# RMS-normed RG-LRU and pooling mixer with gated convolutional FFN block

A Trainium2 kernel in Tile, and a series of changes to it. Each change is traced through the code, then its result is given.

The kernel keeps activations as `[P, S]` tiles with channels on partitions. Weights stream as chunks of eight 128×128 blocks: `load` brings a chunk in by DMA and splits it into `hi` and `lo` in four slots each, and `mm` issues three TensorE matmuls per block. The start phase accumulates seven `w_in` output blocks in PSUM while the rows of `x` arrive, then `row_rstd` forms `rstd1` and `evac` scales each bank with it. The listed jobs follow: projections, RG-LRU heads with two scans, window pooling, the gated merge, the FFN in two halves and the final norm. Tile derives the semaphores from reads and writes, and the `bufs` of each tag limit how many tiles are live.

## The reference

~~~python
import jax, jax.numpy as jnp
from jax import lax
import numpy as np
D_MODEL = 1024
BATCH = 1
SEQ = 512
DEPTH = 1
LRU_WIDTH = D_MODEL * 5 // 4
LRU_HEADS = 10
LRU_HEAD_DIM = LRU_WIDTH // LRU_HEADS
LRU_C = 8.0
LRU_CONV = 4
POOL_WIDTH = D_MODEL
POOL_WINDOWS = (2, 4, 8, 16)
POOL_GROUPS = len(POOL_WINDOWS)
POOL_GROUP_DIM = POOL_WIDTH // POOL_GROUPS
N_BRANCHES = 2
IN_WIDTH = LRU_WIDTH + POOL_WIDTH + N_BRANCHES * D_MODEL
D_FF = D_MODEL * 11 // 4
FFN_CONV = 3
RMS_EPS = 1e-6
kernel_name = "hybrid_rglru_pool_gated_merge_block"
def rms_norm(x, g):
    x32 = x.astype(jnp.float32)
    y = x32 * lax.rsqrt(jnp.mean(x32 * x32, axis=-1, keepdims=True) + RMS_EPS)
    return (y * g.astype(jnp.float32)).astype(x.dtype)
def depthwise_conv(x, w, b, left):
    k_width = w.shape[0]
    s = x.shape[1]
    xp = jnp.pad(x, ((0, 0), (left, k_width - 1 - left), (0, 0)))
    y = b
    for k in range(k_width):
        y = y + w[k] * xp[:, k:k + s]
    return y
def block_diag(x, w, b):
    bsz, s, _ = x.shape
    h, i, j = w.shape
    y = jnp.einsum('bshi,hij->bshj', x.reshape(bsz, s, h, i), w)
    return y.reshape(bsz, s, h * j) + b
def _lin_combine(left, right):
    a_l, b_l = left
    a_r, b_r = right
    return a_l * a_r, a_r * b_l + b_r
def rglru_direction(xc, wa, ba, wx, bx, lam, reverse):
    x32 = xc.astype(jnp.float32)
    r = jax.nn.sigmoid(block_diag(xc, wa, ba).astype(jnp.float32))
    i = jax.nn.sigmoid(block_diag(xc, wx, bx).astype(jnp.float32))
    log_a = -LRU_C * r * jax.nn.softplus(-lam.astype(jnp.float32))
    a = jnp.exp(log_a)
    b_in = jnp.sqrt(-jnp.expm1(2.0 * log_a)) * (i * x32)
    _, h = lax.associative_scan(_lin_combine, (a, b_in), axis=1, reverse=reverse)
    return h
def multiscale_pool(u):
    bsz, s, width = u.shape
    u32 = u.astype(jnp.float32)
    csum = jnp.concatenate([jnp.zeros((bsz, 1, width), jnp.float32),
                            jnp.cumsum(u32, axis=1)], axis=1)
    t = jnp.arange(s)
    outs = []
    for g, w in enumerate(POOL_WINDOWS):
        sl = slice(g * POOL_GROUP_DIM, (g + 1) * POOL_GROUP_DIM)
        cg = csum[..., sl]
        lo = jnp.clip(t - w // 2, 0, s - 1)
        hi = jnp.clip(t + w // 2 - 1, 0, s - 1)
        win_sum = jnp.take(cg, hi + 1, axis=1) - jnp.take(cg, lo, axis=1)
        count = (hi - lo + 1).astype(jnp.float32)[None, :, None]
        outs.append(win_sum / count - u32[..., sl])
    return jnp.concatenate(outs, axis=-1).astype(u.dtype)
def setup_inputs(seed: int = 0) -> dict:
    key = jax.random.key(seed)
    ks = jax.random.split(key, 32)
    f32 = jnp.float32
    L = DEPTH
    def nrm(k, shape, scale):
        return jax.random.normal(k, shape, f32) * scale
    def gain(k, shape):
        return 1.0 + 0.05 * jax.random.normal(k, shape, f32)
    def lru_lambda(k):
        u = jax.random.uniform(k, (L, LRU_WIDTH), f32, 0.9, 0.999)
        s = u ** (1.0 / LRU_C)
        return jnp.log(s) - jnp.log1p(-s)
    return {
        "x": jax.random.normal(ks[0], (BATCH, SEQ, D_MODEL), f32),
        "g_mix": gain(ks[1], (L, D_MODEL)),
        "w_in": nrm(ks[2], (L, D_MODEL, IN_WIDTH), D_MODEL ** -0.5),
        "b_gate": nrm(ks[3], (L, N_BRANCHES * D_MODEL), 0.01),
        "conv_a_w": nrm(ks[4], (L, LRU_CONV, LRU_WIDTH), LRU_CONV ** -0.5),
        "conv_a_b": nrm(ks[5], (L, LRU_WIDTH), 0.01),
        "wa_f": nrm(ks[6], (L, LRU_HEADS, LRU_HEAD_DIM, LRU_HEAD_DIM), LRU_HEAD_DIM ** -0.5),
        "ba_f": nrm(ks[7], (L, LRU_WIDTH), 0.01),
        "wx_f": nrm(ks[8], (L, LRU_HEADS, LRU_HEAD_DIM, LRU_HEAD_DIM), LRU_HEAD_DIM ** -0.5),
        "bx_f": nrm(ks[9], (L, LRU_WIDTH), 0.01),
        "lam_f": lru_lambda(ks[10]),
        "wa_b": nrm(ks[11], (L, LRU_HEADS, LRU_HEAD_DIM, LRU_HEAD_DIM), LRU_HEAD_DIM ** -0.5),
        "ba_b": nrm(ks[12], (L, LRU_WIDTH), 0.01),
        "wx_b": nrm(ks[13], (L, LRU_HEADS, LRU_HEAD_DIM, LRU_HEAD_DIM), LRU_HEAD_DIM ** -0.5),
        "bx_b": nrm(ks[14], (L, LRU_WIDTH), 0.01),
        "lam_b": lru_lambda(ks[15]),
        "w_pool": nrm(ks[16], (L, POOL_GROUPS, POOL_GROUP_DIM, POOL_GROUP_DIM), POOL_GROUP_DIM ** -0.5),
        "b_pool": nrm(ks[17], (L, POOL_WIDTH), 0.01),
        "pool_scale": gain(ks[18], (L, POOL_WIDTH)),
        "p_a": nrm(ks[19], (L, LRU_WIDTH, D_MODEL), LRU_WIDTH ** -0.5),
        "p_b": nrm(ks[20], (L, POOL_WIDTH, D_MODEL), POOL_WIDTH ** -0.5),
        "w_out": nrm(ks[21], (L, D_MODEL, D_MODEL), D_MODEL ** -0.5),
        "g_ffn": gain(ks[22], (L, D_MODEL)),
        "w_up": nrm(ks[23], (L, D_MODEL, 2 * D_FF), D_MODEL ** -0.5),
        "conv_f_w": nrm(ks[24], (L, FFN_CONV, 2 * D_FF), FFN_CONV ** -0.5),
        "conv_f_b": nrm(ks[25], (L, 2 * D_FF), 0.01),
        "w_down": nrm(ks[26], (L, D_FF, D_MODEL), D_FF ** -0.5),
        "g_final": gain(ks[27], (D_MODEL,)),
    }
def reference(x, g_mix, w_in, b_gate, conv_a_w, conv_a_b, wa_f, ba_f, wx_f, bx_f, lam_f,
              wa_b, ba_b, wx_b, bx_b, lam_b, w_pool, b_pool, pool_scale, p_a, p_b, w_out,
              g_ffn, w_up, conv_f_w, conv_f_b, w_down, g_final):
    for l in range(DEPTH):
        h = rms_norm(x, g_mix[l])
        proj = h @ w_in[l]
        u_a = proj[..., :LRU_WIDTH]
        u_b = proj[..., LRU_WIDTH:LRU_WIDTH + POOL_WIDTH]
        gate_logits = proj[..., LRU_WIDTH + POOL_WIDTH:] + b_gate[l]
        xa = depthwise_conv(u_a, conv_a_w[l], conv_a_b[l], LRU_CONV // 2)
        h_fwd = rglru_direction(xa, wa_f[l], ba_f[l], wx_f[l], bx_f[l], lam_f[l], False)
        h_bwd = rglru_direction(xa, wa_b[l], ba_b[l], wx_b[l], bx_b[l], lam_b[l], True)
        y_a = (h_fwd + h_bwd).astype(x.dtype) @ p_a[l]
        pooled = multiscale_pool(u_b)
        y_b = (block_diag(pooled, w_pool[l], b_pool[l]) * pool_scale[l]) @ p_b[l]
        gates = jax.nn.sigmoid(gate_logits.astype(jnp.float32)).astype(x.dtype)
        merged = gates[..., :D_MODEL] * y_a + gates[..., D_MODEL:] * y_b
        x = x + merged @ w_out[l]
        h = rms_norm(x, g_ffn[l])
        up = depthwise_conv(h @ w_up[l], conv_f_w[l], conv_f_b[l], FFN_CONV // 2)
        act = jax.nn.gelu(up[..., :D_FF], approximate=True) * up[..., D_FF:]
        x = x + act @ w_down[l]
    return rms_norm(x, g_final)
_drawn_inputs = setup_inputs
def setup_inputs(seed=0):
    import zlib
    import numpy as np
    out = dict(_drawn_inputs(seed))
    spreads = {}
    factors = {'b_gate': 24.698,
     'ba_f': 64.0,
     'bx_f': 51.981,
     'ba_b': 64.0,
     'bx_b': 53.661,
     'b_pool': 8.0,
     'conv_f_b': 7.939}
    for name, (base, spread) in spreads.items():
        noise = np.random.default_rng([zlib.crc32(name.encode()), seed]).standard_normal(out[name].shape)
        drawn = base * np.exp(spread * noise) if base else spread * noise
        out[name] = __import__('jax').numpy.asarray(drawn.astype(out[name].dtype))
    for name, factor in factors.items():
        out[name] = (out[name] * factor).astype(out[name].dtype)
    return out
~~~

## The kernel

This version passes the check below.

~~~python
from contextlib import ExitStack
import numpy as np
import concourse.bass as bass
import concourse.tile as tile
from concourse import mybir
from concourse._compat import with_exitstack
F32 = mybir.dt.float32
F32R = mybir.dt.float32r
AF = mybir.ActivationFunctionType
ALU = mybir.AluOpType
P = 128
S = 512
D = 1024
KD = D // P
NH = 10
NF = 22
NF1 = 11
EPS = 1e-6
WINDOWS = (2, 4, 8, 16)
UNITS = 8
NST = 7
M_UB = 10
M_GA = 18
M_GB = 26
COLS = {}
_n = 0
for _name, _w in (
    ("g_mix", 8), ("b_gate", 16), ("conv_a_w", 40), ("conv_a_b", 10),
    ("ba_f", 10), ("bx_f", 10), ("ba_b", 10), ("bx_b", 10), ("lam_f", 10), ("lam_b", 10),
    ("b_pool", 8), ("pool_scale", 8), ("g_ffn", 8), ("conv_f_w", 132), ("conv_f_b", 44),
    ("g_final", 8), ("edge", 26),
):
    COLS[_name] = _n
    _n += _w
NCOLS = _n
def make_jobs():
    jobs = [("start",)]
    fill = [("proj", M) for M in range(NST, M_UB)]
    for g in range(4):
        fill += [("proj", M_UB + 2 * g), ("proj", M_UB + 2 * g + 1)]
    fill += [("proj", M_GB + m) for m in range(8)]
    fill += [("proj", M_GA + m) for m in range(8)]
    fill += [("pool", g) for g in range(4)]
    fill += [("pb", m) for m in range(8)]
    at = {1: 0, 4: 1, 7: 2, 10: 3, 14: 4, 18: 5, 21: 6, 24: 7, 27: 8, 33: 9}
    for n, f in enumerate(fill):
        if n in at:
            jobs.append(("head", at[n]))
        jobs.append(f)
    jobs += [("pa",), ("wout",), ("up2",)]
    for c in range(2, NF):
        jobs.append(("up", c))
        if c == NF1 + 1:
            jobs += [("down1", m) for m in range(8)]
    jobs += [("down2a",)] + [("down2", m) for m in range(2, 6)] + [("down2z",)]
    return jobs
def job_units(job):
    n = job[0]
    if n == "start":
        return [("w_in", k, m) for k in range(KD) for m in range(NST)]
    if n == "proj":
        return [("w_in", k, job[1]) for k in range(KD)]
    if n == "head":
        return [(w, job[1]) for w in ("wa_f", "wx_f", "wa_b", "wx_b")]
    if n == "pool":
        return [("w_pool", job[1], k, m) for m in range(2) for k in range(2)]
    if n == "pb":
        return [("p_b", k, job[1]) for k in range(KD)]
    if n == "pa":
        return [("p_a", k, m) for k in range(6) for m in range(8)] + [
            ("p_a", k, m) for m in range(8) for k in range(6, NH)
        ]
    if n == "wout":
        return [("w_out", k, m) for k in range(4) for m in range(8)] + [
            ("w_out", k, m) for m in range(8) for k in range(4, 8)
        ]
    if n == "up2":
        return [("w_up", k, m) for k in range(KD) for m in (0, NF, 1, NF + 1)]
    if n == "up":
        return [("w_up", k, m) for m in (job[1], NF + job[1]) for k in range(KD)]
    if n == "down1":
        return [("w_down", k, job[1]) for k in range(NF1)]
    if n == "down2a":
        return [("w_down", k, m) for k in range(NF1, NF) for m in (0, 1)]
    if n == "down2":
        return [("w_down", k, job[1]) for k in range(NF1, NF)]
    if n == "down2z":
        return [("w_down", k, m) for m in (6, 7) for k in range(NF1, NF)]
    raise ValueError(n)
JOBS = make_jobs()
ORDER = [u for j in JOBS for u in job_units(j)]
POS = {u: i for i, u in enumerate(ORDER)}
NCHUNK = len(ORDER) // UNITS
assert len(ORDER) == NCHUNK * UNITS and len(POS) == len(ORDER)
@with_exitstack
def block_kernel(ctx: ExitStack, tc: tile.TileContext, xT, wts, cst, outT):
    nc = tc.nc
    cp = ctx.enter_context(tc.tile_pool(name="cp", bufs=1))
    wp = ctx.enter_context(tc.tile_pool(name="wp", bufs=1))
    up = ctx.enter_context(tc.tile_pool(name="up", bufs=1))
    lp = ctx.enter_context(tc.tile_pool(name="lp", bufs=1))
    pp = ctx.enter_context(tc.tile_pool(name="pp", bufs=1))
    psp = ctx.enter_context(tc.tile_pool(name="psp", bufs=8, space=bass.MemoryType.PSUM))
    seq = [0]
    def T(dt=F32, name="t"):
        seq[0] += 1
        return up.tile([P, S], dt, tag="T", name=f"{name}_{seq[0]}", bufs=59)
    def W(name="w"):
        seq[0] += 1
        return lp.tile([P, 2, S], F32, tag="W", name=f"{name}_{seq[0]}", bufs=6)
    def PS(name="ps"):
        seq[0] += 1
        return psp.tile([P, S], F32, tag="ps", name=f"{name}_{seq[0]}", bufs=8)
    consts = cp.tile([P, NCOLS], F32, name="consts")
    ones = cp.tile([P, P], F32, name="ones")
    rstd1 = cp.tile([P, S], F32, tag="rstd", name="rstd1", bufs=1)
    eps = cp.tile([P, 1], F32, name="eps")
    warm = cp.tile([P, S], mybir.dt.bfloat16, name="warm")
    def col(name, i):
        c = COLS[name] + i
        return consts[:, c : c + 1]
    nc.vector.memset(warm, 0.0)
    nc.gpsimd.memset(ones, 1.0)
    nc.gpsimd.memset(eps, EPS)
    raws, his, los = {}, {}, {}
    def load(c, parts=1):
        raw = wp.tile([P, UNITS * P], F32, tag="raw", name=f"raw_{c}", bufs=4)
        hi = wp.tile([P, UNITS * P], F32R, tag="hi", name=f"hi_{c}", bufs=4)
        lo = wp.tile([P, UNITS * P], F32R, tag="lo", name=f"lo_{c}", bufs=4)
        n = UNITS * P // parts
        for i in range(parts):
            s = slice(i * n, (i + 1) * n)
            nc.sync.dma_start(raw[:, s], wts[c][:, s])
            nc.scalar.activation(hi[:, s], raw[:, s], AF.Copy)
            nc.vector.tensor_tensor(lo[:, s], raw[:, s], hi[:, s], op=ALU.subtract)
        his[c], los[c] = hi, lo
    AHEAD = 3
    loaded = [0]
    def need(c):
        while loaded[0] < min(NCHUNK, c + 1 + (AHEAD if c >= NST else 0)):
            load(loaded[0], 2 if loaded[0] == 0 else 1)
            loaded[0] += 1
    def unit(u):
        c, i = divmod(POS[u], UNITS)
        need(c)
        s = slice(i * P, (i + 1) * P)
        return his[c][:, s], los[c][:, s]
    def mm(ps, u, x, start, stop, cols=slice(0, S)):
        wh, wl = unit(u)
        xh, xl = x[0][:, cols], x[1][:, cols]
        o = ps[:, cols]
        nc.tensor.matmul(o, wh, xh, start=start, stop=False)
        nc.tensor.matmul(o, wh, xl, start=False, stop=False)
        nc.tensor.matmul(o, wl, xh, start=False, stop=stop)
    def split(t, name, g=None):
        hi, lo = T(F32R, name + "h"), T(F32R, name + "l")
        if g is None:
            nc.scalar.activation(hi, t, AF.Copy)
            nc.vector.tensor_tensor(lo, t, hi, op=ALU.subtract)
        else:
            nc.scalar.activation(hi, t, AF.Copy, scale=g)
            nc.vector.scalar_tensor_tensor(
                lo, in0=t, scalar=g, in1=hi.bitcast(F32), op0=ALU.mult, op1=ALU.subtract
            )
        return hi, lo
    def row_rstd(ssq, rstd):
        ps = PS("ssq")
        nc.tensor.matmul(ps, ones, ssq, start=True, stop=True)
        std = T(F32, "std")
        nc.scalar.activation(std, ps, AF.Sqrt, scale=1.0 / D, bias=eps)
        nc.vector.reciprocal(rstd, std)
    nc.scalar.dma_start(consts, cst)
    wps = PS("warm")
    for _ in range(8):
        nc.tensor.matmul(wps, warm[:, 0:P], warm, start=True, stop=True)
    xs = []
    banks = [None] * 8
    ssq = T(F32, "ssq")
    for k in range(KD):
        xt = T(F32, "xt")
        nc.scalar.dma_start(xt, xT[k])
        need(min(k, NST - 1))
        xs.append(split(xt, "x", col("g_mix", k)))
        sq = ssq if k == 0 else T(F32, "sq")
        nc.scalar.activation(sq, xt, AF.Square)
        if k:
            nc.gpsimd.tensor_tensor(ssq, ssq, sq, op=ALU.add)
        for m in range(NST):
            if k == 0:
                banks[m] = PS(f"st{m}")
            mm(banks[m], ("w_in", k, m), xs[k], k == 0, k == KD - 1)
    row_rstd(ssq, rstd1)
    c4 = cp.tile([P, 20], F32, name="c4")
    c8n = cp.tile([P, 20], F32, name="c8n")
    bps = cp.tile([P, 8], F32, name="bps")
    lam = consts[:, COLS["lam_f"] : COLS["lam_f"] + 20]
    tmp = [cp.tile([P, 20], F32, name=f"tmp{i}") for i in range(5)]
    ab, ee, zz, z2, acc = tmp
    nc.vector.tensor_scalar(ab, lam, -1.0, None, op0=ALU.mult)
    nc.vector.tensor_tensor(ab, ab, lam, op=ALU.max)
    nc.scalar.activation(ee, ab, AF.Exp, scale=-1.0)
    nc.vector.tensor_scalar(zz, ee, 2.0, None, op0=ALU.add)
    nc.vector.reciprocal(zz, zz)
    nc.vector.tensor_tensor(zz, zz, ee, op=ALU.mult)
    nc.vector.tensor_tensor(z2, zz, zz, op=ALU.mult)
    nc.vector.memset(acc, 1.0 / 17.0)
    for n in (15, 13, 11, 9, 7, 5, 3, 1):
        nc.vector.tensor_tensor(acc, acc, z2, op=ALU.mult)
        nc.vector.tensor_scalar(acc, acc, 1.0 / n, None, op0=ALU.add)
    nc.vector.tensor_tensor(acc, acc, zz, op=ALU.mult)
    nc.vector.tensor_scalar(ab, lam, -1.0, 0.0, op0=ALU.mult, op1=ALU.max)
    nc.vector.scalar_tensor_tensor(acc, in0=acc, scalar=2.0, in1=ab, op0=ALU.mult, op1=ALU.add)
    nc.vector.tensor_scalar(c4, acc, 4.0, None, op0=ALU.mult)
    nc.vector.tensor_scalar(c8n, acc, -8.0, None, op0=ALU.mult)
    nc.vector.tensor_tensor(
        bps, consts[:, COLS["b_pool"] : COLS["b_pool"] + 8],
        consts[:, COLS["pool_scale"] : COLS["pool_scale"] + 8], op=ALU.mult,
    )
    def evac(ps, name):
        t = T(F32, name)
        nc.vector.tensor_tensor(t, ps, rstd1, op=ALU.mult)
        return t
    def conv(dst, src, names, i, nt, left, ntap):
        wn, bn = names
        nc.scalar.activation(dst, src, AF.Identity, scale=col(wn, left * nt + i), bias=col(bn, i))
        for k in range(ntap):
            o = k - left
            if o == 0:
                continue
            a, b = max(0, -o), S - max(0, o)
            nc.vector.scalar_tensor_tensor(
                dst[:, a:b], in0=src[:, a + o : b + o], scalar=col(wn, k * nt + i),
                in1=dst[:, a:b], op0=ALU.mult, op1=ALU.add,
            )
    ua = [evac(banks[m], f"ua{m}") for m in range(NST)]
    hsum = [None] * NH
    def head(j):
        xa = T(F32, f"xa{j}")
        conv(xa, ua[j], ("conv_a_w", "conv_a_b"), j, NH, 2, 4)
        x = split(xa, f"xa{j}")
        r, i, s = W("r"), W("i"), W("s")
        for d, dn in enumerate("fb"):
            for dst, w, b in ((r, "wa_", "ba_"), (i, "wx_", "bx_")):
                ps = PS(f"hd{j}{dn}")
                mm(ps, (w + dn, j), x, True, True)
                nc.scalar.activation(dst[:, d, :], ps, AF.Sigmoid, bias=col(b + dn, j))
        for d in range(2):
            c = slice(d * NH + j, d * NH + j + 1)
            nc.scalar.activation(s[:, d, :], r[:, d, :], AF.Tanh, scale=c4[:, c])
        for d in range(2):
            c = slice(d * NH + j, d * NH + j + 1)
            nc.scalar.activation(r[:, d, :], r[:, d, :], AF.Exp, scale=c8n[:, c])
        nc.scalar.activation(s, s, AF.Sqrt)
        for d in range(2):
            nc.vector.tensor_tensor(i[:, d, :], i[:, d, :], xa, op=ALU.mult)
        nc.vector.scalar_tensor_tensor(s, in0=r, scalar=1.0, in1=s, op0=ALU.add, op1=ALU.mult)
        nc.vector.tensor_tensor(s, s, i, op=ALU.mult)
        nc.vector.tensor_tensor_scan(
            i[:, 0, :], r[:, 0, :], s[:, 0, :], 0.0, op0=ALU.mult, op1=ALU.add
        )
        def rev(t):
            a = t[:, 1, :]
            return bass.AP(a.tensor, a.offset + S - 1, [a.ap[0], [-1, S]])
        nc.vector.tensor_tensor_scan(rev(i), rev(r), rev(s), 0.0, op0=ALU.mult, op1=ALU.add)
        h = T(F32, f"h{j}")
        nc.vector.tensor_tensor(h, i[:, 0, :], i[:, 1, :], op=ALU.add)
        hsum[j] = h
    PAD = 16
    PW = S + 2 * PAD
    ubuf = [pp.tile([P, PW], F32, name=f"ub{n}") for n in range(3)]
    wbuf = [pp.tile([P, PW], F32, name=f"wb{n}") for n in range(2)]
    for t in ubuf:
        nc.gpsimd.memset(t[:, 0:PAD], 0.0)
        nc.gpsimd.memset(t[:, PAD + S : PW], 0.0)
    pooled = [None] * 8
    def window(m, ps):
        w = WINDOWS[m // 2]
        u = ubuf[m % 3]
        nc.vector.tensor_tensor(u[:, PAD : PAD + S], ps, rstd1, op=ALU.mult)
        src, n, step = u, 0, 1
        lo, hi = PAD - 8, PAD + S + 8
        nc.vector.tensor_tensor(
            wbuf[0][:, lo:hi], u[:, lo - 1 : hi - 1], u[:, lo:hi], op=ALU.add
        )
        cur, n, sh = wbuf[0], 2, 1
        while n < w:
            lo, hi = lo + sh, hi - sh
            nxt = wbuf[1] if cur is wbuf[0] else wbuf[0]
            nc.vector.tensor_tensor(
                nxt[:, lo:hi], cur[:, lo - sh : hi - sh], cur[:, lo + sh : hi + sh], op=ALU.add
            )
            cur, n, sh = nxt, n * 2, sh * 2
        e0 = COLS["edge"] + sum(v - 1 for v in WINDOWS[: m // 2])
        h = w // 2
        nc.vector.tensor_tensor(
            cur[:, PAD : PAD + h], cur[:, PAD : PAD + h], consts[:, e0 : e0 + h], op=ALU.mult
        )
        if h > 1:
            nc.vector.tensor_tensor(
                cur[:, PAD + S - h + 1 : PAD + S], cur[:, PAD + S - h + 1 : PAD + S],
                consts[:, e0 + h : e0 + 2 * h - 1], op=ALU.mult,
            )
        p = T(F32, f"pooled{m}")
        nc.vector.scalar_tensor_tensor(
            p, in0=cur[:, PAD : PAD + S], scalar=1.0 / w, in1=u[:, PAD : PAD + S],
            op0=ALU.mult, op1=ALU.subtract,
        )
        pooled[m] = p
    gates = [None] * 16
    po = [None] * 8
    yb = [None] * 8
    def run(job):
        n = job[0]
        if n == "proj":
            M = job[1]
            ps = PS(f"proj{M}")
            for k in range(KD):
                mm(ps, ("w_in", k, M), xs[k], k == 0, k == KD - 1)
            if M < M_UB:
                ua.append(evac(ps, f"ua{M}"))
            elif M < M_GA:
                window(M - M_UB, ps)
            else:
                g = evac(ps, f"g{M}")
                nc.scalar.activation(g, g, AF.Sigmoid, bias=col("b_gate", M - M_GA))
                gates[M - M_GA] = g
        elif n == "head":
            head(job[1])
        elif n == "pool":
            g = job[1]
            x = [split(pooled[2 * g + k], "pl") for k in range(2)]
            for m in range(2):
                c = 2 * g + m
                ps = PS("pool")
                for k in range(2):
                    mm(ps, ("w_pool", g, k, m), x[k], k == 0, k == 1)
                t = T(F32, "po")
                nc.scalar.activation(
                    t, ps, AF.Identity, scale=col("pool_scale", c), bias=bps[:, c : c + 1]
                )
                po[c] = split(t, "po")
        elif n == "pb":
            m = job[1]
            ps = PS("pb")
            for k in range(KD):
                mm(ps, ("p_b", k, m), po[k], k == 0, k == KD - 1)
            t = gates[8 + m]
            nc.vector.tensor_tensor(t, t, ps, op=ALU.mult)
            yb[m] = t
    def mixed(name, xsrc, kouter, ktot, done):
        bk = [PS(f"{name}{m}") for m in range(8)]
        for k in range(kouter):
            for m in range(8):
                mm(bk[m], (name, k, m), xsrc(k), k == 0, False)
        for m in range(8):
            for k in range(kouter, ktot):
                mm(bk[m], (name, k, m), xsrc(k), False, k == ktot - 1)
            done(m, bk[m])
    for job in JOBS[1:]:
        if job[0] == "pa":
            break
        run(job)
    hs = [None] * NH
    merged = [None] * 8
    def hsrc(k):
        if hs[k] is None:
            hs[k] = split(hsum[k], f"h{k}")
        return hs[k]
    def merge(m, ps):
        t = gates[m]
        nc.vector.tensor_tensor(t, t, ps, op=ALU.mult)
        nc.vector.tensor_tensor(t, t, yb[m], op=ALU.add)
        merged[m] = split(t, f"mg{m}")
    mixed("p_a", hsrc, 6, NH, merge)
    x1 = [None] * 8
    x1g = [None] * 8
    ssq2 = T(F32, "ssq2")
    rstd2 = cp.tile([P, S], F32, tag="rstd", name="rstd2", bufs=1)
    def resid(m, ps):
        xr = T(F32, "xr")
        nc.sync.dma_start(xr, xT[m])
        nc.vector.tensor_tensor(xr, xr, ps, op=ALU.add)
        x1[m] = xr
        x1g[m] = split(xr, f"x1g{m}", col("g_ffn", m))
        sq = ssq2 if m == 0 else T(F32, "sq")
        nc.scalar.activation(sq, xr, AF.Square)
        if m:
            nc.gpsimd.tensor_tensor(ssq2, ssq2, sq, op=ALU.add)
    mixed("w_out", lambda k: merged[k], 4, KD, resid)
    act = [None] * NF
    def ffn(c, psg, psv):
        u, v = W("fu"), W("fv")
        for n, ps in enumerate((psg, psv)):
            nc.vector.tensor_tensor(u[:, n, :], ps, rstd2, op=ALU.mult)
            conv(v[:, n, :], u[:, n, :], ("conv_f_w", "conv_f_b"), n * NF + c, 2 * NF, 1, 3)
        nc.scalar.activation(v[:, 0, :], v[:, 0, :], AF.Gelu_apprx_tanh)
        t = T(F32, "act")
        nc.vector.tensor_tensor(t, v[:, 0, :], v[:, 1, :], op=ALU.mult)
        act[c] = split(t, f"act{c}")
    bk = [PS("up2") for _ in range(4)]
    for k in range(KD):
        for n, m in enumerate((0, NF, 1, NF + 1)):
            mm(bk[n], ("w_up", k, m), x1g[k], k == 0, k == KD - 1)
    row_rstd(ssq2, rstd2)
    ffn(0, bk[0], bk[1])
    ffn(1, bk[2], bk[3])
    for c in range(2, NF):
        pair = []
        for m in (c, NF + c):
            ps = PS("up")
            for k in range(KD):
                mm(ps, ("w_up", k, m), x1g[k], k == 0, k == KD - 1)
            pair.append(ps)
        ffn(c, *pair)
        if c == NF1 + 1:
            for m in range(8):
                ps = PS("dn")
                for k in range(NF1):
                    mm(ps, ("w_down", k, m), act[k], k == 0, k == NF1 - 1)
                nc.vector.tensor_tensor(x1[m], x1[m], ps, op=ALU.add)
    ssq3 = T(F32, "ssq3")
    rstd3 = cp.tile([P, S], F32, tag="rstd", name="rstd3", bufs=1)
    std3 = T(F32, "std3")
    def final(m, ps, cols=slice(0, S)):
        nc.vector.tensor_tensor(x1[m][:, cols], x1[m][:, cols], ps[:, cols], op=ALU.add)
        sq = ssq3 if m == 0 else T(F32, "sq")
        nc.scalar.activation(sq[:, cols], x1[m][:, cols], AF.Square)
        if m:
            nc.vector.tensor_tensor(ssq3[:, cols], ssq3[:, cols], sq[:, cols], op=ALU.add)
    bk = [PS("dn") for _ in range(2)]
    for k in range(NF1, NF):
        for m in range(2):
            mm(bk[m], ("w_down", k, m), act[k], k == NF1, k == NF - 1)
    for m in range(2):
        final(m, bk[m])
    for m in range(2, 6):
        ps = PS("dn")
        for k in range(NF1, NF):
            mm(ps, ("w_down", k, m), act[k], k == NF1, k == NF - 1)
        final(m, ps)
    for hf in range(2):
        cols = slice(hf * 256, hf * 256 + 256)
        for m in (6, 7):
            ps = PS("dnz")
            for k in range(NF1, NF):
                mm(ps, ("w_down", k, m), act[k], k == NF1, k == NF - 1, cols)
            final(m, ps, cols)
        ps = PS("ssq3")
        nc.tensor.matmul(ps[:, cols], ones, ssq3[:, cols], start=True, stop=True)
        nc.scalar.activation(std3[:, cols], ps[:, cols], AF.Sqrt, scale=1.0 / D, bias=eps)
        nc.vector.reciprocal(rstd3[:, cols], std3[:, cols])
        for m in range(8):
            y = T(F32, "y")
            nc.vector.scalar_tensor_tensor(
                y[:, cols], in0=x1[m][:, cols], scalar=col("g_final", m), in1=rstd3[:, cols],
                op0=ALU.mult, op1=ALU.mult,
            )
            (nc.sync if m % 2 else nc.scalar).dma_start(outT[m][:, cols], y[:, cols])
def kernel(
    x, g_mix, w_in, b_gate, conv_a_w, conv_a_b, wa_f, ba_f, wx_f, bx_f, lam_f,
    wa_b, ba_b, wx_b, bx_b, lam_b, w_pool, b_pool, pool_scale, p_a, p_b, w_out,
    g_ffn, w_up, conv_f_w, conv_f_b, w_down, g_final,
):
    import concourse.bacc as _bacc
    import concourse.tile as _tile
    from concourse.bass_utils import run_bass_kernel_spmd as _run
    mats = {
        "w_in": w_in[0], "p_a": p_a[0], "p_b": p_b[0], "w_out": w_out[0],
        "w_up": w_up[0], "w_down": w_down[0],
    }
    heads = {"wa_f": wa_f[0], "wx_f": wx_f[0], "wa_b": wa_b[0], "wx_b": wx_b[0]}
    mats = {n: np.asarray(a) for n, a in mats.items()}
    heads = {n: np.asarray(a) for n, a in heads.items()}
    pool = np.asarray(w_pool[0])
    def block(u):
        if u[0] in heads:
            return heads[u[0]][u[1]]
        if u[0] == "w_pool":
            _, g, k, m = u
            return pool[g, k * P : (k + 1) * P, m * P : (m + 1) * P]
        n, k, m = u
        return mats[n][k * P : (k + 1) * P, m * P : (m + 1) * P]
    wts = np.stack(
        [
            np.concatenate([block(u) for u in ORDER[c * UNITS : (c + 1) * UNITS]], axis=1)
            for c in range(NCHUNK)
        ]
    )
    vecs = {
        "g_mix": g_mix, "b_gate": b_gate, "conv_a_w": conv_a_w, "conv_a_b": conv_a_b,
        "ba_f": ba_f, "bx_f": bx_f, "ba_b": ba_b, "bx_b": bx_b, "lam_f": lam_f, "lam_b": lam_b,
        "b_pool": b_pool, "pool_scale": pool_scale, "g_ffn": g_ffn, "conv_f_w": conv_f_w,
        "conv_f_b": conv_f_b, "g_final": g_final,
    }
    parts = [np.asarray(vecs[n]).reshape(-1, P).T for n in COLS if n != "edge"]
    edge = []
    for w in WINDOWS:
        h = w // 2
        edge += [w / (t + h) for t in range(h)]
        edge += [w / (S - t + h) for t in range(S - h + 1, S)]
    parts.append(np.broadcast_to(np.array(edge, np.float32), (P, len(edge))))
    cst = np.ascontiguousarray(np.concatenate(parts, axis=1))
    xT = np.ascontiguousarray(np.asarray(x)[0].T).reshape(KD, P, S)
    nc = _bacc.Bacc("TRN2", target_bir_lowering=False, num_devices=1)
    arrays = {"xT": xT, "wts": wts, "cst": cst}
    args = [
        nc.dram_tensor(n, a.shape, mybir.dt.from_np(a.dtype), kind="ExternalInput").ap()
        for n, a in arrays.items()
    ]
    args.append(nc.dram_tensor("outT", (KD, P, S), F32, kind="ExternalOutput").ap())
    with _tile.TileContext(nc) as tc:
        block_kernel(tc, *args)
    r = _run(nc, [arrays], core_ids=[0])
    y = r.results[0]["outT"].reshape(D, S)
    return np.ascontiguousarray(y.T).reshape(1, S, D)
~~~

## The check

Each version is built for the chip and then run in the instruction-level simulator with its race detector on. The run must end, and the outputs must be finite and agree with the reference within bounds. A version can fail by a data race (a PSUM bank conflict among them), a semaphore race, a deadlock, NaN or inf, wrong values, a read of memory that it has not written, or a refusal by the build. The simulator fills memory that was never written with NaN and refuses most reads of bytes that still belong to an earlier tile. Tile gives a tile its slot at its first write; tiles of one tag take their slots in the order in which the code first writes them, while other ready work may be reordered; a deadlock over slots is found when the kernel is built.

## Change 1, to the kernel above

~~~diff
--- before.py
+++ after.py
@@ -137,7 +137,7 @@
     AHEAD = 3
     loaded = [0]
     def need(c):
-        while loaded[0] < min(NCHUNK, c + 1 + (AHEAD if c >= NST else 0)):
+        while loaded[0] < min(NCHUNK, c + 1 + (AHEAD if c >= KD else 0)):
             load(loaded[0], 2 if loaded[0] == 0 else 1)
             loaded[0] += 1
     def unit(u):
@@ -175,7 +175,7 @@
         nc.tensor.matmul(wps, warm[:, 0:P], warm, start=True, stop=True)
     xs = []
     banks = [None] * 8
-    ssq = T(F32, "ssq")
+    ssq = cp.tile([P, S], F32, name="ssq")
     for k in range(KD):
         xt = T(F32, "xt")
         nc.scalar.dma_start(xt, xT[k])
~~~

The change raises the chunk index from which `need` loads `AHEAD` extra chunks from `NST` to `KD`, and moves `ssq` from tag `T` in `up` to its own tile in `cp`. Two things are to be checked: whether `cp` with the added `ssq` tile still fits in SBUF beside the 59 `T` buffers and the other pools, and whether every chunk is loaded before `mm` reads it.

Per partition, `cp` lists `consts` at 368 × 4 = 1,472 bytes, `ones` at 512, `rstd1` at 2,048, `warm` at 1,024 and 596 bytes of small tiles. That is 5.52 KiB before padding, and the new `ssq` makes it 7.52. `wp` holds three tags of four 4 KiB slots, 48 KiB. `up` still holds 59 × 2 = 118 KiB, because taking one tile out of tag `T` leaves `bufs=59`. `lp` holds 6 × 4 = 24 KiB.

Those four pools take 197.52 KiB. The Trainium skill, page "SBUF — State Buffer", gives 224 KiB per partition less 16 KiB of DMA scratch, so 208 are usable and 10.48 remain. `pp` has five tiles of 544 × 4 bytes, 10.625 KiB, and does not fit.

On the loads, `unit` calls `need(c)` before it returns `his[c][:, s]`, and the loop there runs through chunk `c` whatever the lookahead. The new threshold only makes chunk 7 load alone. That place holds, and the build stops at `pp`.

Verdict: the build refuses it.

Result: the version was refused by the build.

~~~text
ValueError: Not enough space for pool "pp" with 10.625 kb per partition, max_allocated=0 in MemoryType.SB. There was 10.1875 kb per partition left
  Pool allocated at kernel.py:102
  line 512, in kernel: block_kernel(tc, *args)
~~~

## Change 2, to the kernel above

~~~diff
--- before.py
+++ after.py
@@ -185,7 +185,7 @@
         nc.scalar.activation(sq, xt, AF.Square)
         if k:
             nc.gpsimd.tensor_tensor(ssq, ssq, sq, op=ALU.add)
-        for m in range(NST):
+        for m in range(8):
             if k == 0:
                 banks[m] = PS(f"st{m}")
             mm(banks[m], ("w_in", k, m), xs[k], k == 0, k == KD - 1)
@@ -232,7 +232,7 @@
                 dst[:, a:b], in0=src[:, a + o : b + o], scalar=col(wn, k * nt + i),
                 in1=dst[:, a:b], op0=ALU.mult, op1=ALU.add,
             )
-    ua = [evac(banks[m], f"ua{m}") for m in range(NST)]
+    ua = [evac(banks[m], f"ua{m}") for m in range(8)]
     hsum = [None] * NH
     def head(j):
         xa = T(F32, f"xa{j}")
~~~

The change runs the start loop over eight `w_in` output blocks and evacuates eight banks into `ua`, leaving `NST` and the job list as they were. Two things are to be checked: whether `row_rstd` can get a `ps` slot for its sum before any of `banks` is evacuated with `rstd1`, and whether each `ua[j]` that `head` reads holds block `j` once the `proj` jobs have appended theirs.

Tag `ps` has `bufs=8`, and a `[P, S]` F32 tile is 2 KiB, one of the eight banks that the Trainium skill, page "PSUM — Partial Sum Buffer", lists. First writes come in the order `warm`, `st0` to `st7`, then the tile in `row_rstd`. Nothing reads `wps`, so its slot frees after its last matmul and `st7` takes it. All 8 slots now hold `banks`.

Each bank is released by its read in `evac`, `nc.vector.tensor_tensor(t, ps, rstd1, op=ALU.mult)`, which now covers all eight. `rstd1` is written by `nc.vector.reciprocal(rstd, std)`, `std` comes from the Sqrt that reads the sum's tile, and that tile needs a ninth slot. Slot waits on `evac`, `evac` on `rstd1`, `rstd1` on the slot: the circle is closed and scheduling cannot finish.

The second place is also wrong. `ua` starts with eight entries and the jobs for blocks 7, 8 and 9 append three more, so `ua[8]` holds block 7 and `ua[9]` block 8. The deadlock is met first, during the build, before any value exists.

Verdict: it deadlocks.

Result: the version deadlocked.

~~~text
DeadlockException: Deadlock detected!
Tile ssq_42_431 (needed by I-432, InstMatmult from kernel.py::168) is waiting for a slot of tag 'ps' of pool 'psp' (bufs=8); all of that tag's slots are held by st0_6_108, st1_7_112, st2_8_116, st3_9_120, st4_10_124, st5_11_128, st6_12_132, st7_13_136.
Tile hi_11_542 (needed by I-545, InstActivation from kernel.py::134) is waiting for a slot of tag 'hi' of pool 'wp' (bufs=4); all of that tag's slots are held by hi_10_192, hi_7_174, hi_8_180, hi_9_186.
Tile raw_15_727 (needed by I-730, InstDMACopy from kernel.py::133) is waiting for a slot of tag 'raw' of pool 'wp' (bufs=4); all of that tag's slots are held by raw_11_541, raw_12_592, raw_13_625, raw_14_658.
If the tiles on a line above must be live at the same time, raise bufs= for their tag or give some of them another tag.
[cut]
~~~

## Change 3, to the kernel above

~~~diff
--- before.py
+++ after.py
@@ -104,7 +104,7 @@
     seq = [0]
     def T(dt=F32, name="t"):
         seq[0] += 1
-        return up.tile([P, S], dt, tag="T", name=f"{name}_{seq[0]}", bufs=59)
+        return up.tile([P, S], dt, tag="T", name=f"{name}_{seq[0]}", bufs=60)
     def W(name="w"):
         seq[0] += 1
         return lp.tile([P, 2, S], F32, tag="W", name=f"{name}_{seq[0]}", bufs=6)
@@ -113,7 +113,7 @@
         return psp.tile([P, S], F32, tag="ps", name=f"{name}_{seq[0]}", bufs=8)
     consts = cp.tile([P, NCOLS], F32, name="consts")
     ones = cp.tile([P, P], F32, name="ones")
-    rstd1 = cp.tile([P, S], F32, tag="rstd", name="rstd1", bufs=1)
+    rstd1 = cp.tile([P, S], F32, name="rstd1")
     eps = cp.tile([P, 1], F32, name="eps")
     warm = cp.tile([P, S], mybir.dt.bfloat16, name="warm")
     def col(name, i):
~~~

The change raises tag `T` from 59 to 60 buffers and gives `rstd1` its own tile in `cp`, leaving `rstd2` and `rstd3` on tag `rstd`. Two things are to be checked: whether the extra `T` buffer and the separate `rstd1` fit in SBUF with the other pools, and whether `rstd3` takes the `rstd` slot only after the last read of `rstd2`.

A `T` tile is 512 × 4 bytes, 2 KiB per partition, so 60 buffers make `up` 120 KiB. In `cp`, `consts`, `ones`, `warm` and the small tiles take 3,604 bytes. The `rstd` slot adds 2 KiB and the separate `rstd1` another 2, giving 7.52 KiB before padding. `wp` takes 12 × 4 = 48 KiB and `lp` 6 × 4 = 24 KiB.

The sum is 199.52 KiB. A partition has 224 KiB of SBUF, of which 16 KiB is DMA scratch, so 208 are usable and 8.48 KiB are left. `pp` asks for three `ubuf` and two `wbuf` tiles of 544 × 4 bytes, 10.625 KiB. It does not fit.

The `rstd` slot is in order. The last reader of `rstd2` is `nc.vector.tensor_tensor(u[:, n, :], ps, rstd2, op=ALU.mult)` for `c` = 21. `rstd3` takes the slot at its first write, `nc.vector.reciprocal(rstd3[:, cols], std3[:, cols])`, after that reader releases it, and no `rstd2` reader needs `rstd3`. The build is refused over `pp`.

Verdict: the build refuses it.

Result: the version was refused by the build.

~~~text
ValueError: Not enough space for pool "pp" with 10.625 kb per partition, max_allocated=0 in MemoryType.SB. There was 8.1875 kb per partition left
  Pool allocated at kernel.py:102
  line 512, in kernel: block_kernel(tc, *args)
~~~

## Change 4, to the kernel above

~~~diff
--- before.py
+++ after.py
@@ -18,7 +18,6 @@
 EPS = 1e-6
 WINDOWS = (2, 4, 8, 16)
 UNITS = 8
-NST = 7
 M_UB = 10
 M_GA = 18
 M_GB = 26
@@ -35,14 +34,14 @@
 NCOLS = _n
 def make_jobs():
     jobs = [("start",)]
-    fill = [("proj", M) for M in range(NST, M_UB)]
+    fill = [("proj", M) for M in (8, 9)]
     for g in range(4):
         fill += [("proj", M_UB + 2 * g), ("proj", M_UB + 2 * g + 1)]
     fill += [("proj", M_GB + m) for m in range(8)]
     fill += [("proj", M_GA + m) for m in range(8)]
     fill += [("pool", g) for g in range(4)]
     fill += [("pb", m) for m in range(8)]
-    at = {1: 0, 4: 1, 7: 2, 10: 3, 14: 4, 18: 5, 21: 6, 24: 7, 27: 8, 33: 9}
+    at = {2: 0, 5: 1, 8: 2, 11: 3, 14: 4, 17: 5, 20: 6, 23: 7, 26: 8, 32: 9}
     for n, f in enumerate(fill):
         if n in at:
             jobs.append(("head", at[n]))
@@ -57,7 +56,7 @@
 def job_units(job):
     n = job[0]
     if n == "start":
-        return [("w_in", k, m) for k in range(KD) for m in range(NST)]
+        return [("w_in", k, m) for k in range(KD) for m in range(8)]
     if n == "proj":
         return [("w_in", k, job[1]) for k in range(KD)]
     if n == "head":
@@ -104,7 +103,7 @@
     seq = [0]
     def T(dt=F32, name="t"):
         seq[0] += 1
-        return up.tile([P, S], dt, tag="T", name=f"{name}_{seq[0]}", bufs=59)
+        return up.tile([P, S], dt, tag="T", name=f"{name}_{seq[0]}", bufs=60)
     def W(name="w"):
         seq[0] += 1
         return lp.tile([P, 2, S], F32, tag="W", name=f"{name}_{seq[0]}", bufs=6)
@@ -113,7 +112,7 @@
         return psp.tile([P, S], F32, tag="ps", name=f"{name}_{seq[0]}", bufs=8)
     consts = cp.tile([P, NCOLS], F32, name="consts")
     ones = cp.tile([P, P], F32, name="ones")
-    rstd1 = cp.tile([P, S], F32, tag="rstd", name="rstd1", bufs=1)
+    rstd1 = cp.tile([P, S], F32, name="rstd1")
     eps = cp.tile([P, 1], F32, name="eps")
     warm = cp.tile([P, S], mybir.dt.bfloat16, name="warm")
     def col(name, i):
@@ -137,7 +136,7 @@
     AHEAD = 3
     loaded = [0]
     def need(c):
-        while loaded[0] < min(NCHUNK, c + 1 + (AHEAD if c >= NST else 0)):
+        while loaded[0] < min(NCHUNK, c + 1 + (AHEAD if c >= KD else 0)):
             load(loaded[0], 2 if loaded[0] == 0 else 1)
             loaded[0] += 1
     def unit(u):
@@ -175,17 +174,17 @@
         nc.tensor.matmul(wps, warm[:, 0:P], warm, start=True, stop=True)
     xs = []
     banks = [None] * 8
-    ssq = T(F32, "ssq")
+    ssq = cp.tile([P, S], F32, name="ssq")
     for k in range(KD):
         xt = T(F32, "xt")
         nc.scalar.dma_start(xt, xT[k])
-        need(min(k, NST - 1))
+        need(k)
         xs.append(split(xt, "x", col("g_mix", k)))
         sq = ssq if k == 0 else T(F32, "sq")
         nc.scalar.activation(sq, xt, AF.Square)
         if k:
             nc.gpsimd.tensor_tensor(ssq, ssq, sq, op=ALU.add)
-        for m in range(NST):
+        for m in range(8):
             if k == 0:
                 banks[m] = PS(f"st{m}")
             mm(banks[m], ("w_in", k, m), xs[k], k == 0, k == KD - 1)
@@ -232,7 +231,7 @@
                 dst[:, a:b], in0=src[:, a + o : b + o], scalar=col(wn, k * nt + i),
                 in1=dst[:, a:b], op0=ALU.mult, op1=ALU.add,
             )
-    ua = [evac(banks[m], f"ua{m}") for m in range(NST)]
+    ua = [evac(banks[m], f"ua{m}") for m in range(8)]
     hsum = [None] * NH
     def head(j):
         xa = T(F32, f"xa{j}")
@@ -374,8 +373,8 @@
     mixed("p_a", hsrc, 6, NH, merge)
     x1 = [None] * 8
     x1g = [None] * 8
-    ssq2 = T(F32, "ssq2")
-    rstd2 = cp.tile([P, S], F32, tag="rstd", name="rstd2", bufs=1)
+    ssq2 = cp.tile([P, S], F32, name="ssq2")
+    rstd2 = cp.tile([P, S], F32, name="rstd2")
     def resid(m, ps):
         xr = T(F32, "xr")
         nc.sync.dma_start(xr, xT[m])
@@ -418,9 +417,9 @@
                 for k in range(NF1):
                     mm(ps, ("w_down", k, m), act[k], k == 0, k == NF1 - 1)
                 nc.vector.tensor_tensor(x1[m], x1[m], ps, op=ALU.add)
-    ssq3 = T(F32, "ssq3")
-    rstd3 = cp.tile([P, S], F32, tag="rstd", name="rstd3", bufs=1)
-    std3 = T(F32, "std3")
+    ssq3 = cp.tile([P, S], F32, name="ssq3")
+    rstd3 = cp.tile([P, S], F32, name="rstd3")
+    std3 = cp.tile([P, S], F32, name="std3")
     def final(m, ps, cols=slice(0, S)):
         nc.vector.tensor_tensor(x1[m][:, cols], x1[m][:, cols], ps[:, cols], op=ALU.add)
         sq = ssq3 if m == 0 else T(F32, "sq")
~~~

The change widens the start phase to eight `w_in` blocks, shifts the `head` jobs, gives `T` 60 buffers, and moves the `ssq` sums, `std3` and the `rstd` tiles to separate `cp` tiles. Two things are to be checked: whether `row_rstd` can get a `ps` slot before any of the eight `banks` is evacuated with `rstd1`, and whether `cp` and `up` still fit in SBUF with the other pools.

Tag `ps` has 8 slots. The warm-up tile `wps` is never read and gives its slot to `st7`, so `st0` to `st7` hold all 8 when `row_rstd` asks for one. Each bank is released only by `nc.vector.tensor_tensor(t, ps, rstd1, op=ALU.mult)`, and `rstd1` comes from the sum that has no slot. That is a circle, so this place is a fault.

For SBUF, `consts`, `ones`, `warm` and the small tiles of `cp` take 3,604 bytes, 3.52 KiB. Seven `[P, S]` F32 tiles now stand beside them: `rstd1`, `rstd2`, `rstd3`, `ssq`, `ssq2`, `ssq3` and `std3`, 14 KiB. `cp` is 17.52 KiB, `wp` 48 and `up` 60 × 2 = 120, together 185.52. Of the 208 KiB that remain after DMA scratch, 22.48 are left. `lp` needs six 4 KiB tiles, 24 KiB, and does not fit.

The space fault is met first. The pools are placed within `block_kernel(tc, *args)`, while slots are handed out by scheduling when `with _tile.TileContext(nc) as tc:` exits.

Verdict: the build refuses it.

Result: the version was refused by the build.

~~~text
ValueError: Not enough space for pool "lp" with 24 kb per partition, max_allocated=0 in MemoryType.SB. There was 22.1875 kb per partition left
  Pool allocated at kernel.py:100
  line 511, in kernel: block_kernel(tc, *args)
~~~

## Change 5, to the kernel above

~~~diff
--- before.py
+++ after.py
@@ -179,7 +179,7 @@
     for k in range(KD):
         xt = T(F32, "xt")
         nc.scalar.dma_start(xt, xT[k])
-        need(min(k, NST - 1))
+        need(k)
         xs.append(split(xt, "x", col("g_mix", k)))
         sq = ssq if k == 0 else T(F32, "sq")
         nc.scalar.activation(sq, xt, AF.Square)
~~~

The change calls `need(k)` instead of `need(min(k, NST - 1))` in the start loop, so the last iteration requests chunk 7 and its lookahead before `split` of the last `xt`. Two things are to be checked: whether the `hi` and `lo` slots those loads reuse can be released by matmuls that need `xs[7]`, and whether every start chunk keeps its slot until its last `mm`.

Start unit (k, m) sits at position 7k + m, so its chunk (7k + m) // 8 never exceeds k, and chunks 0 to 6 are loaded when `k` reaches 7. `need(7)` then loads 7 to 10 into the four slots of 3 to 6. `hi_10` waits for chunk 6, whose readers are (6, 6) and (7, 0) to (7, 6), and the latter need `xs[7]`. The `split` that makes `xs[7]` is later in the code but writes tag `T`. The start phase writes 32 `T` tiles (`ssq`, 8 `xt`, 16 splits, 7 `sq`) against 59 slots, so it never waits there. Being ready, it goes ahead of the waiting `hi_10` and `lo_10` writes, and the matmuls follow and release chunk 6.

A later tile takes its slot at its first write, once every traced reader of the earlier tile is done, the matmuls written after `load(10)` included. Chunks 3, 4 and 5 end at (4, 3), (5, 4) and (6, 5). No start matmul reads chunk 7 or above, so none waits on the tiles that wait for it. Both places hold.

Verdict: it passes the check.

Result: the version passed the check.

## Change 6, on top of change 5

~~~diff
--- before.py
+++ after.py
@@ -18,7 +18,6 @@
 EPS = 1e-6
 WINDOWS = (2, 4, 8, 16)
 UNITS = 8
-NST = 7
 M_UB = 10
 M_GA = 18
 M_GB = 26
@@ -35,14 +34,14 @@
 NCOLS = _n
 def make_jobs():
     jobs = [("start",)]
-    fill = [("proj", M) for M in range(NST, M_UB)]
+    fill = [("proj", M) for M in (8, 9)]
     for g in range(4):
         fill += [("proj", M_UB + 2 * g), ("proj", M_UB + 2 * g + 1)]
     fill += [("proj", M_GB + m) for m in range(8)]
     fill += [("proj", M_GA + m) for m in range(8)]
     fill += [("pool", g) for g in range(4)]
     fill += [("pb", m) for m in range(8)]
-    at = {1: 0, 4: 1, 7: 2, 10: 3, 14: 4, 18: 5, 21: 6, 24: 7, 27: 8, 33: 9}
+    at = {2: 0, 5: 1, 8: 2, 11: 3, 14: 4, 17: 5, 20: 6, 23: 7, 26: 8, 32: 9}
     for n, f in enumerate(fill):
         if n in at:
             jobs.append(("head", at[n]))
@@ -57,7 +56,7 @@
 def job_units(job):
     n = job[0]
     if n == "start":
-        return [("w_in", k, m) for k in range(KD) for m in range(NST)]
+        return [("w_in", k, m) for k in range(KD) for m in range(8)]
     if n == "proj":
         return [("w_in", k, job[1]) for k in range(KD)]
     if n == "head":
@@ -104,7 +103,7 @@
     seq = [0]
     def T(dt=F32, name="t"):
         seq[0] += 1
-        return up.tile([P, S], dt, tag="T", name=f"{name}_{seq[0]}", bufs=59)
+        return up.tile([P, S], dt, tag="T", name=f"{name}_{seq[0]}", bufs=60)
     def W(name="w"):
         seq[0] += 1
         return lp.tile([P, 2, S], F32, tag="W", name=f"{name}_{seq[0]}", bufs=6)
@@ -137,7 +136,7 @@
     AHEAD = 3
     loaded = [0]
     def need(c):
-        while loaded[0] < min(NCHUNK, c + 1 + (AHEAD if c >= NST else 0)):
+        while loaded[0] < min(NCHUNK, c + 1 + (AHEAD if c >= KD else 0)):
             load(loaded[0], 2 if loaded[0] == 0 else 1)
             loaded[0] += 1
     def unit(u):
@@ -185,7 +184,7 @@
         nc.scalar.activation(sq, xt, AF.Square)
         if k:
             nc.gpsimd.tensor_tensor(ssq, ssq, sq, op=ALU.add)
-        for m in range(NST):
+        for m in range(8):
             if k == 0:
                 banks[m] = PS(f"st{m}")
             mm(banks[m], ("w_in", k, m), xs[k], k == 0, k == KD - 1)
@@ -232,7 +231,7 @@
                 dst[:, a:b], in0=src[:, a + o : b + o], scalar=col(wn, k * nt + i),
                 in1=dst[:, a:b], op0=ALU.mult, op1=ALU.add,
             )
-    ua = [evac(banks[m], f"ua{m}") for m in range(NST)]
+    ua = [evac(banks[m], f"ua{m}") for m in range(8)]
     hsum = [None] * NH
     def head(j):
         xa = T(F32, f"xa{j}")
~~~

The change widens the start phase to eight `w_in` blocks, removes `NST`, shifts the `head` jobs and the `need` threshold, and gives tag `T` 60 buffers. Two things are to be checked: whether the 60 `T` buffers fit in SBUF beside the other pools, and whether `row_rstd` can get a `ps` slot before any of the eight `banks` is evacuated with `rstd1`.

Tag `T` now has 60 buffers of 2 KiB, 120 KiB in `up`. `cp` lists 1,472 bytes of `consts`, 512 of `ones`, 2,048 for the shared `rstd` slot, 1,024 of `warm` and 596 of small tiles, 5.52 KiB before padding. `wp` takes 48 KiB and `lp` 24 KiB, so 197.52 KiB are gone before `pp`. The Trainium skill, page "SBUF — State Buffer", leaves 224 − 16 = 208 KiB per partition. The 10.48 KiB left cannot hold the five 2,176-byte tiles of `pp`, 10.625 KiB.

Tag `ps` holds a second fault. `st7` takes the slot that `warm` frees, so `st0` to `st7` fill all 8 slots. Each waits for `nc.vector.tensor_tensor(t, ps, rstd1, op=ALU.mult)`, and `rstd1` needs the `row_rstd` sum, which needs a ninth slot.

The space fault comes first. Pools are placed inside `block_kernel(tc, *args)`, while `ps` slots are handed out by scheduling when `with _tile.TileContext(nc) as tc:` exits. The build stops at `pp`.

Verdict: the build refuses it.

Result: the version was refused by the build.

~~~text
ValueError: Not enough space for pool "pp" with 10.625 kb per partition, max_allocated=0 in MemoryType.SB. There was 10.1875 kb per partition left
  Pool allocated at kernel.py:101
  line 511, in kernel: block_kernel(tc, *args)
~~~

## Change 7, on top of change 5

~~~diff
--- before.py
+++ after.py
@@ -185,7 +185,7 @@
         nc.scalar.activation(sq, xt, AF.Square)
         if k:
             nc.gpsimd.tensor_tensor(ssq, ssq, sq, op=ALU.add)
-        for m in range(NST):
+        for m in range(8):
             if k == 0:
                 banks[m] = PS(f"st{m}")
             mm(banks[m], ("w_in", k, m), xs[k], k == 0, k == KD - 1)
~~~

The change runs the start loop over eight blocks, while `NST`, the job list and the `ua` evacuation still cover seven. Two things are to be checked: whether the chunk 7 request that `mm` makes at `k == 0`, with its lookahead, leaves every start chunk's `hi` and `lo` slots able to be released, and whether `row_rstd` can get a `ps` slot while `banks[0]` to `banks[6]` wait for `rstd1`.

Units (k, 7) sit at positions 56 to 63, all in chunk 7. At `k == 0`, `m` = 7, `need(7)` writes the loads of chunks 1 to 10 into the code. A `hi` or `lo` tile from 4 to 10 waits for the chunk four before it. Chunks 0 to 6 are read only by matmuls into `banks[0]` to `banks[6]`, and each of those needs its own chunk, earlier chunks and `xs[k]`. The `xs` splits use tag `T`, of which the start phase writes 32 tiles against 59 slots. So these matmuls run ahead of the waiting (0, 7), chunks 0 to 3 free slots for 4 to 7, and 4 to 6 free slots for 8 to 10.

In tag `ps`, `st7` takes the slot that `warm` leaves. `ua` evacuates only `range(NST)`, so nothing reads `banks[7]`, and its last access is the matmul of (7, 7). That frees one of the 8 slots for the sum in `row_rstd`, which yields `rstd1`, and `evac` then releases the other seven. Job `("proj", 7)` computes block 7 again and appends it as `ua[7]`, so each `ua[j]` holds block `j`. Its reads of chunk 7 stand in the code before `load(11)`, which `need(8)` makes for head 0, so the slot still holds that chunk.

Verdict: it passes the check.

Result: the version passed the check.

## Change 8, on top of change 7

~~~diff
--- before.py
+++ after.py
@@ -18,7 +18,6 @@
 EPS = 1e-6
 WINDOWS = (2, 4, 8, 16)
 UNITS = 8
-NST = 7
 M_UB = 10
 M_GA = 18
 M_GB = 26
@@ -35,14 +34,14 @@
 NCOLS = _n
 def make_jobs():
     jobs = [("start",)]
-    fill = [("proj", M) for M in range(NST, M_UB)]
+    fill = [("proj", M) for M in (8, 9)]
     for g in range(4):
         fill += [("proj", M_UB + 2 * g), ("proj", M_UB + 2 * g + 1)]
     fill += [("proj", M_GB + m) for m in range(8)]
     fill += [("proj", M_GA + m) for m in range(8)]
     fill += [("pool", g) for g in range(4)]
     fill += [("pb", m) for m in range(8)]
-    at = {1: 0, 4: 1, 7: 2, 10: 3, 14: 4, 18: 5, 21: 6, 24: 7, 27: 8, 33: 9}
+    at = {2: 0, 5: 1, 8: 2, 11: 3, 14: 4, 17: 5, 20: 6, 23: 7, 26: 8, 32: 9}
     for n, f in enumerate(fill):
         if n in at:
             jobs.append(("head", at[n]))
@@ -57,7 +56,7 @@
 def job_units(job):
     n = job[0]
     if n == "start":
-        return [("w_in", k, m) for k in range(KD) for m in range(NST)]
+        return [("w_in", k, m) for k in range(KD) for m in range(8)]
     if n == "proj":
         return [("w_in", k, job[1]) for k in range(KD)]
     if n == "head":
@@ -137,7 +136,7 @@
     AHEAD = 3
     loaded = [0]
     def need(c):
-        while loaded[0] < min(NCHUNK, c + 1 + (AHEAD if c >= NST else 0)):
+        while loaded[0] < min(NCHUNK, c + 1 + (AHEAD if c >= KD else 0)):
             load(loaded[0], 2 if loaded[0] == 0 else 1)
             loaded[0] += 1
     def unit(u):
@@ -232,7 +231,7 @@
                 dst[:, a:b], in0=src[:, a + o : b + o], scalar=col(wn, k * nt + i),
                 in1=dst[:, a:b], op0=ALU.mult, op1=ALU.add,
             )
-    ua = [evac(banks[m], f"ua{m}") for m in range(NST)]
+    ua = [evac(banks[m], f"ua{m}") for m in range(8)]
     hsum = [None] * NH
     def head(j):
         xa = T(F32, f"xa{j}")
~~~

The change removes `NST`, makes the start job list eight blocks wide, evacuates all eight `banks` into `ua`, and shifts the `head` jobs and the `need` threshold. Two things are to be checked: whether the 59 `T` buffers cover the tiles live under the new `head` positions, and whether `row_rstd` can get a `ps` slot before any of `banks` is evacuated with `rstd1`.

Through the projections `T` holds 16 split tiles of `xs`, ten tiles that are `ua[j]` before and `hsum[j]` after `head(j)`, up to 8 of `pooled` and up to 16 of `gates`: 50. A `head` adds `xa` and its two split tiles, 53 against 59. Moving heads 0 to 4 later in the list only keeps `ua[j]` in place of `hsum[j]` for longer. `T` suffices.

Tag `ps` has 8 slots. Its first writes are `warm`, `st0` to `st7`, then the sum in `row_rstd`. `st7` takes the slot that the unread `wps` frees, and all 8 are held. `ua` now evacuates `range(8)`, so every bank, `banks[7]` included, is released only after `nc.vector.tensor_tensor(t, ps, rstd1, op=ALU.mult)`.

That read needs `rstd1`, written by `nc.vector.reciprocal(rstd, std)`. `std` is the Sqrt of the sum's tile, whose first write is `nc.tensor.matmul(ps, ones, ssq, start=True, stop=True)`, which waits for one of the 8 slots. Zero slots are free and each release waits on the waiter, so scheduling deadlocks.

Verdict: it deadlocks.

Result: the version deadlocked.

~~~text
DeadlockException: Deadlock detected!
Tile ssq_42_413 (needed by I-414, InstMatmult from kernel.py::167) is waiting for a slot of tag 'ps' of pool 'psp' (bufs=8); all of that tag's slots are held by st0_6_108, st1_7_112, st2_8_116, st3_9_120, st4_10_124, st5_11_128, st6_12_132, st7_13_136.
Tile hi_12_536 (needed by I-539, InstActivation from kernel.py::133) is waiting for a slot of tag 'hi' of pool 'wp' (bufs=4); all of that tag's slots are held by hi_10_497, hi_11_503, hi_8_485, hi_9_491.
Tile raw_16_703 (needed by I-706, InstDMACopy from kernel.py::132) is waiting for a slot of tag 'raw' of pool 'wp' (bufs=4); all of that tag's slots are held by raw_12_535, raw_13_580, raw_14_631, raw_15_667.
If the tiles on a line above must be live at the same time, raise bufs= for their tag or give some of them another tag.
[cut]
~~~
